# A change to a kernel

A Trainium2 kernel in raw Bass. Each change is traced through the code before it is run; then its result is given, and at the end why.

## The inputs

From the reference program:

~~~python
D_MODEL = 1024
BATCH = 1
SEQ = 256
DEPTH = 2
GRID_W = 64
CTX_LEN = 256
N_MIXERS = 3
MOD_CHUNKS = 6
NORM_EPS = 1e-6
SGU_CHUNK = 128
SGU_WIDTH = 2 * D_MODEL
SGU_GROUPS = 8
SGU_GROUP_DIM = SGU_WIDTH // SGU_GROUPS
POOL_WINDOWS = (2, 4, 8, 16)
POOL_WIDTH = D_MODEL
POOL_GROUPS = len(POOL_WINDOWS)
POOL_GROUP_DIM = POOL_WIDTH // POOL_GROUPS
HEAD_DIM = 128
N_Q_HEADS = D_MODEL // HEAD_DIM
N_KV_HEADS = 2
Q_PER_KV = N_Q_HEADS // N_KV_HEADS
AXIS_DIM = HEAD_DIM // 2
ROPE_THETA = 10000.0
ATTN_BLOCK = 128
PEER_HEADS = 8
PEER_KEYS = 128
PEER_EXPERTS = PEER_KEYS * PEER_KEYS
PEER_TOPK = 16
PEER_QDIM = 256
PEER_HALF = PEER_QDIM // 2
PEER_CHUNK = 128
kernel_name = 'hybrid_diffusion_sgu_pool_gqa_peer'
_drawn_inputs = setup_inputs
def setup_inputs(seed: int = 0) -> dict:
    key = jax.random.key(seed)
    ks = iter(jax.random.split(key, 32))
    def nrm(shape, scale):
        return jax.random.normal(next(ks), shape, jnp.float32) * scale
    d = D_MODEL
    n_sgu = len(range(0, DEPTH, N_MIXERS))
    n_pool = len(range(1, DEPTH, N_MIXERS))
    n_attn = len(range(2, DEPTH, N_MIXERS))
    qkv_w = (N_Q_HEADS + 2 * N_KV_HEADS) * HEAD_DIM
    return {
        'x': nrm((BATCH, SEQ, d), 1.0),
        'c': nrm((BATCH, d), 1.0),
        'ctx': nrm((BATCH, CTX_LEN, d), 1.0),
        'c_ctx': nrm((d,), 1.0),
        'ada_w': nrm((DEPTH, d, MOD_CHUNKS * d), 0.5 * d ** -0.5),
        'ada_b': nrm((DEPTH, MOD_CHUNKS * d), 0.02),
        'norm1_g': 1.0 + nrm((DEPTH, d), 0.05),
        'norm2_g': 1.0 + nrm((DEPTH, d), 0.05),
        'sgu_w_in': nrm((n_sgu, d, 2 * SGU_WIDTH), d ** -0.5),
        'sgu_v_gain': 1.0 + nrm((n_sgu, SGU_WIDTH), 0.05),
        'sgu_w_s': nrm((n_sgu, SGU_GROUPS, SGU_CHUNK, SGU_CHUNK), SGU_CHUNK ** -0.5),
        'sgu_b_s': 1.0 + nrm((n_sgu, SGU_GROUPS, SGU_CHUNK), 0.05),
        'sgu_w_out': nrm((n_sgu, SGU_WIDTH, d), SGU_WIDTH ** -0.5),
        'pool_w_in': nrm((n_pool, d, POOL_WIDTH), d ** -0.5),
        'pool_w_grp': nrm((n_pool, POOL_GROUPS, POOL_GROUP_DIM, POOL_GROUP_DIM), POOL_GROUP_DIM ** -0.5),
        'pool_scale': 1.0 + nrm((n_pool, POOL_WIDTH), 0.05),
        'pool_w_out': nrm((n_pool, POOL_WIDTH, d), POOL_WIDTH ** -0.5),
        'attn_w_qkv': nrm((n_attn, d, qkv_w), d ** -0.5),
        'attn_q_gain': 1.0 + nrm((n_attn, HEAD_DIM), 0.05),
        'attn_k_gain': 1.0 + nrm((n_attn, HEAD_DIM), 0.05),
        'attn_w_o': nrm((n_attn, N_Q_HEADS * HEAD_DIM, d), (N_Q_HEADS * HEAD_DIM) ** -0.5),
        'peer_w_q': nrm((DEPTH, d, PEER_HEADS * PEER_QDIM), d ** -0.5),
        'peer_k1': nrm((DEPTH, PEER_HEADS, PEER_KEYS, PEER_HALF), PEER_HALF ** -0.5),
        'peer_k2': nrm((DEPTH, PEER_HEADS, PEER_KEYS, PEER_HALF), PEER_HALF ** -0.5),
        'peer_u': nrm((DEPTH, PEER_EXPERTS, d), d ** -0.5),
        'peer_v': nrm((DEPTH, PEER_EXPERTS, d), PEER_HEADS ** -0.5),
        'final_gain': 1.0 + nrm((d,), 0.05),
    }
def setup_inputs(seed=0):
    import zlib
    import numpy as np
    out = dict(_drawn_inputs(seed))
    spreads = {}
    factors = {'norm2_g': 2.966, 'sgu_v_gain': 4.01, 'sgu_b_s': 4.168, 'pool_scale': 4.04}
    for name, (base, spread) in spreads.items():
        noise = np.random.default_rng([zlib.crc32(name.encode()), seed]).standard_normal(out[name].shape)
        drawn = base * np.exp(spread * noise) if base else spread * noise
        out[name] = __import__('jax').numpy.asarray(drawn.astype(out[name].dtype))
    for name, factor in factors.items():
        out[name] = (out[name] * factor).astype(out[name].dtype)
    return out
~~~

## The kernel

This version passes the check below. Parts that the changes do not touch are left out, as marked.

~~~python
from contextlib import ExitStack
import concourse.bass as bass
import numpy as np
from concourse import mybir
P = 128
D = 1024
KT = D // P
T = 256
TT = T // P
LAYERS = 2
CHUNKS = 6
EPS = 1e-6
SGU_W = 2048
SGU_FT = SGU_W // P
SGU_G = 8
# ... lines 16 to 18 left out
HK = HEADS * TOPK
# ... lines 20 to 22 left out
RAW = 4
BANKS = 4
HALF = 512
# ... lines 26 to 32 left out
BASE = {}
TOTAL = 0
for _name, _layer, _tiles in STREAM:
    BASE[_name, _layer] = TOTAL
    TOTAL += _tiles
def build(nc, xt_d, c_d, ada_d, adab_d, n1_d, n2_d, fg_d, w_in_d, vg_d, ws_d, bs_d, w_out_d, p_in_d, p_grp_d,
# ... lines 39 to 42 left out
    ds = bass.ds
# ... lines 44 to 50 left out
    with ctx:
        def sb(name, shape, dt=fp32, at=None):
            return (at or ctx).enter_context(nc.sbuf_tensor(name, shape, dt))
        def sem(name):
            return ctx.enter_context(nc.semaphore(name))
        XT = sb("XT", [P, KT, T])
        with ExitStack() as one:
            raw = [sb(f"raw{s}", [P, KT * P], at=one) for s in range(RAW)]
        wL = [sb(f"wL{s}", [P, KT * P], f32r) for s in range(RAW)]
        wH = [sb(f"wH{s}", [P, KT * P], f32r) for s in range(RAW)]
# ... lines 61 to 64 left out
        hH, hL = hX[:, :, 0, :], hX[:, :, 1, :]
# ... lines 66 to 89 left out
        eps = sb("eps", [P, 1])
        mean_w = sb("mean_w", [P, P])
        ident = sb("ident", [P, P])
        iota = sb("iota", [P, KEYS])
        tick = sb("tick", [P, 8])
        ssq = sb("ssq", [P, 8])
        ssum = sb("ssum", [P, TT])
        vstd = sb("vstd", [P, TT])
# ... lines 98 to 102 left out
        with ExitStack() as mix:
            UV = sb("UV", [P, 32, T], at=mix)
            gH = sb("gH", [P, SGU_FT, T], f32r, at=mix)
            gL = sb("gL", [P, SGU_FT, T], f32r, at=mix)
            vtok = sb("vtok", [P, TT, SGU_W], at=mix)
            sq = sb("sq", [P, KT, T], at=mix)
            hf = sb("hf", [P, KT, T], at=mix)
            bs = sb("bs", [P, SGU_G, P], at=mix)
            ws = sb("ws", [P, SGU_G, P], at=mix)
# ... lines 112 to 118 left out
        with ExitStack() as ad:
# ... lines 120 to 123 left out
            acc_s = sb("acc_s", [P, 3, D], at=ad)
# ... lines 125 to 133 left out
            S = sb("S", [P, TT, 2 * HEADS, KEYS], at=tk)
# ... lines 135 to 150 left out
        ring = [ctx.enter_context(nc.psum_tensor(f"ring{b}", [P, 512], fp32)) for b in range(BANKS)]
        O = [ctx.enter_context(nc.psum_tensor(f"O{b}", [P, 512], fp32)) for b in range(4)]
# ... lines 153 to 155 left out
        s_small = sem("s_small")
# ... lines 157 to 163 left out
        s_acc = sem("s_acc")
        s_modp = sem("s_modp")
        s_mod = sem("s_mod")
        s_raw = [sem(f"s_raw{x}") for x in range(RAW)]
        s_h = sem("s_h")
        s_l0 = sem("s_l0")
        s_l1 = sem("s_l1")
        s_low = sem("s_low")
        s_low_p = sem("s_low_p")
        s_pe = sem("s_pe")
        s_bank_a = sem("s_bank_a")
        s_bank_v = sem("s_bank_v")
        s_res = sem("s_res")
        s_sq = sem("s_sq")
        s_ms = sem("s_ms")
        s_std = sem("s_std")
# ... lines 180 to 191 stand in the diff
        s_vn = sem("s_vn")
        s_mixed = sem("s_mixed")
        s_sv = sem("s_sv")
        s_gf = sem("s_gf")
        s_gH = sem("s_gH")
        s_gL = sem("s_gL")
# ... lines 198 to 215 left out
        s_vstep = sem("s_vstep")
        s_out = sem("s_out")
        block = ctx.enter_context(nc.Block())
        def pool_bank(n):
            return (O[0], O[1], O[2], O[3], ring[2], ring[3], O[0], O[1])[n]
        def score_bank(b, tt):
            return O[2 * (b % 2) + tt]
# ... lines 223 to 228 stand in the diff
        FIRST, SMALL = 16 * len(first_loads), 16 * len(small_loads)
        NORMS = 2 * LAYERS + 1
        ADA_FRONT, ADA_U0, ADA_V0, ADA_U1 = 2 * KT, 5 * KT, 6 * KT, 11 * KT
        ADA_U = (ADA_U0, ADA_U1)
        ADA_END = 12 * KT
        ADA_SLOTS = tuple(s for s in range(12) if s % 3 < 2)
# ... lines 235 to 237 left out
        W_V, W_U, W_OUT = BASE["w_v", 0], BASE["w_u", 0], BASE["w_out", 0]
# ... lines 239 to 242 left out
        HALVES = (0, BASE["p_in", 1] - BASE["u", 0])
# ... lines 244 to 246 left out
        def _(sp):
            def load(src, base, i, s, first=False):
                if not first:
                    sp.wait_ge(s_pe, 4 * i + (base + s - 3))
                tile = src[s] if first else src[ds(4 * i + s, 1)]
                sp.dma_start(raw[s % RAW][:, :], tile).then_inc(s_raw[s % RAW], 16)
            def load_ada(place, m):
                sp.wait_ge(s_acc, m - len(place) + 1)
                sp.dma_start(place[m % len(place)][:, :], ada_d[m]).then_inc(s_ada[m % 4], 16)
            def load_ada_v(x, k):
                sp.wait_ge(s_acc, KT * x + (ADA_V0 + k - 3))
                sp.dma_start(ada_v[k % 4][:, :], ada_d[ds(KT * x + (ADA_V0 + k), 1)]).then_inc(s_ada[k % 4], 16)
            for dst, src in first_loads:
                sp.dma_start(dst, src).then_inc(s_first, 16)
            for m in range(ADA_FRONT):
                sp.dma_start(ada_f[m][:, :], ada_d[(m + KT) % ADA_FRONT]).then_inc(s_front[m], 16)
# ... lines 263 to 316 left out
            for p in range(4):
                sp.wait_ge(s_hf, p + 1)
                sp.dma_start(out_d[:, 2 * p:2 * p + 2, :], hf[:, 2 * p:2 * p + 2, :]).then_inc(s_out, 16)
            sp.wait_ge(s_out, 64)
        @block.gpsimd
        def _(pool):
            pool.memset(ident[:, :], 0.0).then_inc(s_const, 1)
            pool.memset(mean_w[:, :], 1.0 / D).then_inc(s_const, 1)
            pool.memset(eps[:, :], EPS).then_inc(s_const, 1)
# ... lines 326 to 328 left out
            pool.wait_ge(s_const, 5)
            pool.affine_select(out=ident[:, :], in_=ident[:, :], compare_op=ALU.not_equal, fill=1.0, base=0,
                               pattern=[[-1, P]], channel_multiplier=1).then_inc(s_const, 1)
            def low_second(base, i, s, n=1):
                pool.wait_ge(s_h, 4 * i + (base + s + 1))
                nc.gpsimd.tensor_tensor(wL[s % RAW][:, HALF:], raw[s % RAW][:, HALF:], wH[s % RAW][:, HALF:].bitcast(fp32),
# ... lines 335 to 342 stand in the diff
                nc.gpsimd.tensor_tensor(wL[s % RAW][:, :], raw[s % RAW][:, :], wH[s % RAW][:, :].bitcast(fp32),
                                        ALU.subtract).then_inc(s_low_p, 1)
            for layer in range(LAYERS):
                base, end = (0, BASE["p_in", 1])[layer], BASE["u", layer]
                if layer == 0:
                    front_low(0)
# ... lines 349 to 358 left out
                if layer == 0:
                    pool.wait_ge(s_h, BASE["p_in", 1] + 3)
                    pool.wait_ge(s_acc, ADA_U1)
                    pool.dma_start(UV[:, 0:8, :], p_grp_d).then_inc(s_late, 16)
                    pool.wait_ge(s_pe, BASE["v", 0] + 116)
# ... lines 364 to 366 left out
        def _(act):
            def split_high(base, i, s):
                act.wait_ge(s_raw[s % RAW], 16 * i + (base + s) // 4 * 16 + 16)
                nc.scalar.activation(wH[s % RAW][:, :], raw[s % RAW][:, :], ACT.Copy).then_inc(s_h, 1)
            def ahead(base, i, s):
                split_high(base, i, s + 3)
            def square(j):
                return nc.scalar.activation(sq[:, j, :], XT[:, j, :], ACT.Square).then_inc(s_sq, 1)
            def root(n):
                act.wait_ge(s_ms, n + 1)
                for tt in range(TT):
                    nc.scalar.activation(std[:, tt:tt + 1], O[tt][:, 0:1], ACT.Sqrt, bias=eps[:, :]).then_inc(s_std, 1)
# ... lines 379 to 386 stand in the diff
                if n < NORMS - 1:
                    for k in range(KT):
# ... lines 389 to 394 stand in the diff
            def warm():
                nc.scalar.activation(tick[:, 6:7], eps[:, :], ACT.Gelu)
            def warm_root():
                nc.scalar.activation(tick[:, 6:7], eps[:, :], ACT.Sqrt)
            act.wait_ge(s_first, FIRST)
            nc.scalar.activation(csT[:, :], csT[:, :], ACT.Silu).then_inc(s_silu, 1)
            act.wait_ge(s_const, 6)
            warm_root()
            act.wait_ge(s_x, 16)
            for j in range(KT):
                square(j)
            act.wait_ge(s_const, 6)
            norm(0)
# ... lines 408 to 440 stand in the diff
                            if 0 < 2 * j + kk < 15:
                                ahead(W_OUT, j // 2, 2 * (j % 2) + kk)
                            if j == 0 and kk:
                                warm_root()
                        if j:
                            act.wait_ge(s_bank_v, 4 + j)
# ... lines 447 to 449 left out
                else:
# ... lines 451 to 456 left out
                    for j in range(KT):
                        ahead(base, j // 4, j % 4)
                        act.wait_ge(s_pe, base + j + 1)
# ... lines 460 to 558 left out
                for tt in range(TT):
                    nc.scalar.activation(otok[:, tt, 0:512], O[2 * tt][:, :], ACT.Copy).then_inc(s_oc_a, 1)
                act.wait_ge(s_pe, base + EXP_TILES)
                nc.scalar.activation(otok[:, 1, 512:1024], O[3][:, :], ACT.Copy).then_inc(s_oc_a, 1)
# ... lines 563 to 567 left out
        def _(dve):
            steps = [0]
            def step(ins):
                steps[0] += 1
                ins.then_inc(s_vstep, 1)
                return steps[0]
            def after(n):
                dve.wait_ge(s_vstep, n)
            def low_first(base, i, s, n=1):
                width = D if base < W_OUT and base + 4 * i + s < W_OUT else HALF
# ... lines 578 to 587 stand in the diff
                                        ALU.subtract).then_inc(s_low, 1)
            def ahead(base, i, s):
                low_first(base, i, s + 2)
            def ahead_whole(base, i, s):
                low_tile(base, i, s + 2)
            def add_ada(sums, x, tile, m, k):
                a, w = sums[:, x, :], csT[:, k:k + 1]
                if k == 0:
                    nc.vector.tensor_scalar(a, tile[:, :], w, None, ALU.mult).then_inc(s_acc, 1)
                else:
                    dve.wait_ge(s_acc, m)
                    nc.vector.scalar_tensor_tensor(a, tile[:, :], w, a, ALU.mult, ALU.add).then_inc(s_acc, 1)
# ... lines 600 to 602 left out
            def ada_tile(place, sums, x, m):
                dve.wait_ge(s_ada[m % 4], 16 * ((m - ADA_FRONT) // 4 + 1))
                add_ada(sums, x, place[m % len(place)], m, m % KT)
            def ada_tile_v(x, k):
                dve.wait_ge(s_ada[k % 4], 32 * x + 16 * ((ADA_V0 - ADA_FRONT + k) // 4 + 1))
                a, t, w = acc_v[:, ds(x, 1), :].rearrange("p a d -> p (a d)"), ada_v[k % 4][:, :], csT[:, k:k + 1]
                if k == 0:
                    nc.vector.tensor_scalar(a, t, w, None, ALU.mult).then_inc(s_acc, 1)
                else:
                    dve.wait_ge(s_acc, KT * x + (ADA_V0 + k))
                    nc.vector.scalar_tensor_tensor(a, t, w, a, ALU.mult, ALU.add).then_inc(s_acc, 1)
            def modulations(n, chunks, bank, norms, unit=None):
                lo, hi = chunks[0] * KT, (chunks[-1] + 1) * KT
                dve.wait_ge(s_modp, n)
                last = step(nc.vector.tensor_tensor(mod[:, lo:hi], bank[:, 0:hi - lo], adab[:, lo:hi], ALU.add))
                after(last)
                if unit is not None:
                    last = step(nc.vector.tensor_scalar(mod[:, lo:hi], mod[:, lo:hi], unit, None, ALU.mult))
                for m in norms:
                    gain = (n1, n2)[m % 2]
                    last = step(nc.vector.scalar_tensor_tensor(gs[:, m, :], modcol(m // 2, 3 * (m % 2) + 1), 1.0,
                                                               gain[:, m // 2 * KT:m // 2 * KT + KT], ALU.add, ALU.mult))
                after(last)
                nc.vector.memset(tick[:, 0:1], 0.0).then_inc(s_mod, 1)
# ... lines 627 to 636 left out
            def norm(n):
# ... lines 638 to 641 left out
                if n == NORMS - 1:
                    for k in range(KT):
                        ins = nc.vector.scalar_tensor_tensor(hf[:, k, :], XT[:, k, :], fg[:, k:k + 1], O[2][:, 0:T], ALU.mult,
# ... lines 645 to 664 left out
            def window_ready(g):
# ... lines 666 to 669 left out
                half = float(1 << g)
# ... lines 671 to 676 left out
            nc.vector.memset(tick[:, 2:3], 0.0).then_inc(s_bank_a, 4)
# ... lines 678 to 681 left out
            modulations(1, (1,), O[3], (0,))
            for m in range(KT + 3, ADA_FRONT):
                ada_front(m)
                if m == ADA_FRONT - 2:
                    inverse_root(0)
            dve.wait_ge(s_x, 16)
            dve.wait_ge(s_rstd, 1)
# ... lines 689 to 706 stand in the diff
                    def gate_tile(f):
                        dve.wait_ge(s_mixed, f + 1)
                        g = f // (SGU_FT // SGU_G)
                        nc.vector.scalar_tensor_tensor(
                            hf[:, f % 8, :].rearrange("p (c t) -> p c t", c=TT),
                            O[f % 4][:, 0:T].rearrange("p (c t) -> p c t", c=TT), vg[:, f:f + 1],
                            bs[:, g:g + 1, :].to_broadcast([P, TT, P]), ALU.mult, ALU.add).then_inc(s_sv, 1)
                    def gate_by(f):
                        dve.wait_ge(s_sv, f + 1)
                        dve.wait_ge(s_bank_a, 4 + SGU_FT + f + 1)
                        nc.vector.tensor_tensor(UV[:, SGU_FT + f, :], hf[:, f % 8, :], UV[:, f, :], ALU.mult)\
                            .then_inc(s_gf, 1)
                    def gated_low(f):
                        dve.wait_ge(s_gH, f + 1)
                        nc.vector.tensor_tensor(gL[:, f, :], UV[:, SGU_FT + f, :], gH[:, f, :].bitcast(fp32),
                                                ALU.subtract).then_inc(s_gL, 1)
                    for t in range(16):
                        ahead(W_U, t // 4, t % 4)
# ... lines 725 to 760 stand in the diff
                                ahead(W_OUT, j // 2, 2 * (j % 2) + s)
                            if 2 * j + s - 1 in ADA_W_OUT:
                                ada_tile(ada_o, acc_s, 2, m)
                                m += 1
                        dve.wait_ge(s_pe, W_OUT + 4 * (j // 2) + 3 + j % 2)
                        residual(0, 2, j, ring[j % 4]).then_inc(s_bank_v, 1)
                else:
                    base = BASE["p_in", 1]
                    W = PAD + T + PAD
# ... lines 770 to 773 left out
                    def pooled_low(n):
                        dve.wait_ge(s_gH, SGU_FT + n + 1)
                        f = POOL_ORDER[n]
                        nc.vector.scalar_tensor_tensor(gL[:, n, :], pool_bank(n)[:, 0:T], ps[:, f:f + 1],
                                                       gH[:, n, :].bitcast(fp32), ALU.mult, ALU.subtract).then_inc(s_gL, 1)
                    def pool(j):
# ... lines 780 to 784 left out
                        lo, hi, cur = 1, W - 1, 0
                        for m in range(1, g + 1):
                            r = 1 << (m - 1)
                            lo, hi = lo + r, hi - r
# ... lines 789 to 794 left out
                        nc.vector.tensor_tensor(pooled, pooled, z2[:, :, PAD:PAD + T], ALU.subtract).then_inc(s_pooled, 1)
# ... lines 796 to 826 left out
                def best_keys(m):
                    tt, j = m // 4 % 2, m // 8 * 4 + m % 4
# ... lines 829 to 836 left out
                def topk_step(n):
# ... lines 838 to 841 left out
                    elif n < 39:
                        tt, h = (n - 23) // 8, (n - 23) % 8
# ... lines 844 to 867 left out
                    elif n < 65:
                        group, part = (n - 41) // 3, (n - 41) % 3
                        tt, side, hh = group // 4, group // 2 % 2, group % 2
                        half = HK // 2
# ... lines 872 to 1038 left out
                dve.wait_ge(s_pe, base + EXP_TILES)
                nc.vector.tensor_copy(otok[:, 0, 512:1024], O[1][:, :]).then_inc(s_oc_v, 1)
                for j in range(KT):
                    if j % 2 == 0:
                        dve.wait_ge(s_ot, layer * 4 + j // 2 + 1)
                    residual(layer, 5, j, ring[j // 2], j % 2).then_inc(s_res, 1)
# ... lines 1045 to 1048 left out
        def _(pe):
            mm = nc.tensor.matmul
            def tile_product(base, i, s, bank, xH, xL, k0=0, first=True, last=True, pairs=None, whole=None, by_pool=None):
                if whole is not None:
                    pe.wait_ge(s_low, 4 * i + (base - WHOLE[whole] + s + 1))
                if by_pool is not None:
                    pe.wait_ge(s_low_p, 4 * i + (base - BY_POOL[by_pool] + s + 1))
                for k in range(KT):
                    if whole is None and by_pool is None and k % 4 == 0 and (k == 0 or base >= W_OUT):
                        pe.wait_ge((s_l0, s_l1)[k // 4], 4 * i + (base - HALVES[base >= BASE["p_in", 1]] + s + 1))
                    if pairs and k % 2 == 0:
                        pe.wait_ge(pairs[0], pairs[1] + pairs[2] * (k // 2 + 1))
                    a, b = wH[s % RAW][:, k * P:k * P + P], wL[s % RAW][:, k * P:k * P + P]
                    mm(bank[:, 0:T], a, xH[:, k0 + k, :], start=(first and k == 0), stop=False)
                    mm(bank[:, 0:T], a, xL[:, k0 + k, :], start=False, stop=False)
                    ins = mm(bank[:, 0:T], b, xH[:, k0 + k, :], start=False, stop=(last and k == KT - 1))
                ins.then_inc(s_pe, 1)
            def first_tiles(base, n, emptied, before, count):
                def high(t, k):
                    mm(ring[t][:, 0:T], wH[t][:, k * P:k * P + P], hH[:, k, :], start=(k == 0), stop=False)
                    mm(ring[t][:, 0:T], wL[t][:, k * P:k * P + P], hH[:, k, :], start=False, stop=False)
                def low(t, k):
                    ins = mm(ring[t][:, 0:T], wH[t][:, k * P:k * P + P], hL[:, k, :], start=False, stop=(k == KT - 1))
# ... lines 1072 to 1081 stand in the diff
                    if k % 4 == 0:
                        weights(k // 4, 2)
                    pe.wait_ge(s_hH, KT * n + k + 1)
                    for t in range(2):
                        high(t, k)
                    if count > 2 and k > 3:
                        if k == 4:
                            weights(0, 3)
                        high(2, k - 4)
                        low(2, k - 4)
                    pe.wait_ge(s_hin, KT * n + k + 1)
                    for t in range(2):
                        low(t, k)
                if count > 2:
                    weights(1, 3)
# ... lines 1097 to 1102 stand in the diff
                with pe.Fori(lo // 4, (tiles if hi is None else hi) // 4) as i:
                    for s in range(4):
                        pe.wait_ge(emptied, 4 * i + (before + s + 1))
                        tile_product(base, i, s, ring[s], hH, hL, **made)
            def mean(n, j):
                pe.wait_ge(s_sq, KT * n + j + 1)
                for tt in range(TT):
                    ins = mm(O[tt][:, 0:1], sq[:, j, tt * P:tt * P + P], mean_w[:, 0:1], start=(j == 0), stop=(j == KT - 1))
                if j == KT - 1:
                    ins.then_inc(s_ms, 1)
            def spread(n):
                pe.wait_ge(s_inv, n + 1)
                for tt in range(TT):
                    ins = mm(O[2][:, tt * P:tt * P + P], inv[:, tt:tt + 1].to_broadcast([P, P]), ident[:, :],
                             start=True, stop=True)
                ins.then_inc(s_rstd, 1)
            def keep_clock(n, bank=None):
                for _ in range(n):
                    mm((ring[3] if bank is None else bank)[:, 0:P], mean_w[:, :], ident[:, :], start=True, stop=True)
            def modulations(sums, lo, hi, summed, bank, signal=True):
                pe.wait_ge(s_acc, summed)
                for x in range(lo, hi):
                    for j in range(KT):
                        at = KT * (x - lo) + j
                        ins = mm(bank[:, at:at + 1], sums[:, x, j * P:j * P + P], ones[:, :], start=True, stop=True)
                if signal:
                    ins.then_inc(s_modp, 1)
            def mix_tile(f):
                if f == 0:
                    pe.wait_ge(s_vn, TT)
                if f >= 4:
# ... lines 1134 to 1140 stand in the diff
                pe.wait_ge(s_pooled, n // 2 + 1)
                if n == 3:
                    pe.wait_ge(s_mod, 7)
                if n in (4, 5):
                    pe.wait_ge(s_bank_v, 4 + KT + n + 3)
                if n > 5:
                    pe.wait_ge(s_gL, SGU_FT + n - 5)
                wg = UV[:, 0:8, :].rearrange("p a b -> p (a b)")
                for kk in range(2):
                    at, k = (2 * f + kk) * P, f // 2 * 2 + kk
                    ins = mm(pool_bank(n)[:, 0:T], wg[:, at:at + P], vtok[:, 0, k * T:k * T + T],
                             start=(kk == 0), stop=(kk == 1))
                ins.then_inc(s_pg, 1)
            def scores(layer, j):
                pe.wait_ge(s_bank_a, 4 + ACT_EVACS + ACT_PER_LAYER * layer + j + 1)
# ... lines 1156 to 1158 left out
                for tt in range(TT):
                    ins = mm(score_bank(b, tt)[:, j % 4 * P:j % 4 * P + P], UV[:, j, tt * P:tt * P + P],
                             keys[:, j % 2, j // 2, :], start=True, stop=True)
                    if j % 4 == 3:
                        ins.then_inc(s_sc, 1)
            pe.wait_ge(s_const, 6)
            pe.wait_ge(s_acc, 4)
# ... lines 1166 to 1169 left out
            keep_clock(6)
            pe.wait_ge(s_acc, ADA_FRONT - 3)
            keep_clock(5)
            spread(0)
            keep_clock(2)
            modulations(acc_f, 1, 2, ADA_FRONT, O[3][:, KT:])
# ... lines 1176 to 1217 stand in the diff
                                     pairs=(s_gL, KT * kk, 2) if t in (0, 2) else None)
                        if kk and i:
                            mean(1, j - 2)
                        if t == 13:
                            pe.wait_ge(s_sv, SGU_FT)
                            modulations(acc_s, 2, 3, ADA_U0, O[3])
                else:
                    first_tiles(BASE["p_in", 1], 2, s_bank_v, KT, 3)
# ... lines 1226 to 1228 left out
                            tile_product(BASE["p_in", 1], j // 4, j % 4, ring[j % 4], hH, hL)
# ... lines 1230 to 1265 left out
                def grids(i, x, band):
                    pe.wait_ge(s_one, 2 * i + ((2 * layer + band) * NGRP + x + 1))
                    for t in range(GRP):
                        grid = (O, ring)[band][x][:, t * BAND:(t + 1) * BAND]
                        for part in range(2):
                            ins = mm(grid, oneB[x][:, t, :], oneA[x][:, t, part, :], start=(part == 0), stop=(part == 1))
# ... lines 1272 to 1275 left out
                for a in range(3):
                    for tt in range(TT):
                        ins = nc.tensor.transpose(O[a][:, tt * P:tt * P + P], sel[:, a, tt, :], ident[:, :])
# ... lines 1279 to 1287 left out
                def wide_product(base, i, s, bank):
                    pe.wait_ge(s_low, 4 * i + (base - WHOLE[layer] + s + 1))
                    for k in range(KT):
                        mm(bank[:, :], wH[s][:, k * P:k * P + P], hX[:, k, :, :].rearrange("p two t -> p (two t)"),
                           start=(k == 0), stop=False)
                        ins = mm(bank[:, 0:T], wL[s][:, k * P:k * P + P], hH[:, k, :], start=False, stop=(k == KT - 1))
# ... lines 1294 to 1310 left out
                def values(i, s, first=False, last=False):
                    pe.wait_ge(s_gL2, 4 * i + (layer * EXP_TILES + s + 1))
                    pe.wait_ge(s_low, 4 * i + (base - WHOLE[layer] + s + 1))
                    for half in range(2):
                        high = wH[s][:, half * HALF:half * HALF + HALF]
                        low = wL[s][:, half * HALF:half * HALF + HALF]
                        for tt in range(TT):
# ... lines 1318 to 1322 left out
                            ins = mm(o[:, :], b, high, start=False, stop=last)
# ... lines 1324 to 1347 left out
                if layer == 0:
                    pe.wait_ge(s_mod, 6)
                    keep_clock(4, ring[3])
                for j in range(KT):
                    if j == 0:
                        pe.wait_ge(s_oc_a, (TT + 1) * layer + TT)
                    if j == 4:
                        pe.wait_ge(s_oc_a, (TT + 1) * (layer + 1))
                        pe.wait_ge(s_oc_v, layer + 1)
                    for tt in range(TT):
                        ins = nc.tensor.transpose(ring[j // 2][:, (j % 2) * T + tt * P:(j % 2) * T + tt * P + P],
                                                  otok[:, tt, j * P:j * P + P], ident[:, :])
                    if j % 2:
                        ins.then_inc(s_ot, 1)
# ... lines 1362 to 1368 left out
def tiles_of(w, n_in):
    n = w.shape[-1]
    w = w.reshape(n_in, KT, P, n // P, P).transpose(3, 0, 2, 1, 4)
    return np.ascontiguousarray(w.reshape(n // P * n_in, P, KT * P))
def kernel(**inputs):
    import concourse.bacc as bacc
    from concourse.bass_utils import run_bass_kernel_spmd
# ... lines 1376 to 1381 stand in the diff
        "ada": np.ascontiguousarray(a["ada_w"].reshape(LAYERS, KT, P, CHUNKS, D).transpose(0, 3, 1, 2, 4)
                                    .reshape(LAYERS * CHUNKS * KT, P, D)),
        "adab": cols(a["ada_b"]),
# ... lines 1385 to 1391 stand in the diff
        "w_out": np.ascontiguousarray(tiles_of(a["sgu_w_out"][0], 2).reshape(KT // 2, 2, 2, P, D)
                                      .transpose(0, 2, 1, 3, 4).reshape(2 * KT, P, D)),
        "p_in": tiles_of(a["pool_w_in"][0], 1)[POOL_ORDER],
        "p_grp": np.ascontiguousarray(
            a["pool_w_grp"][0].reshape(PG, 2, P, 2, P).transpose(2, 0, 3, 1, 4).reshape(P, 8, T)),
        "ps": cols(a["pool_scale"]),
        "p_out": tiles_of(a["pool_w_out"][0].reshape(KT, P, D)[POOL_ORDER].reshape(D, D), 1),
# ... lines 1399 to 1412 left out
~~~

## The check

Each version is built for the chip and then run in the instruction-level simulator with its race detector on. The run must end, and the outputs must be finite and agree with the reference within bounds. A version can fail by a data race, a semaphore race, a deadlock, NaN or inf, wrong values, a read of memory that it has not written, or a refusal by the build. The simulator fills memory that was never written with NaN and refuses most reads of bytes that still belong to an earlier tile. The race detector takes semaphore waits and drains, with what follows from them, as order. Queue order serves between TensorE's matmuls and transposes, except in the row-tile case below; on another engine it does not order a compute instruction's write after an earlier compute instruction's read, whatever the distance. It also counts as data races, when nothing orders them, two engines on one PSUM bank and 32-partition quadrant, reads included; two matmuls from different row tiles of one tiling mode into one bank and quadrant; and two Pool instructions in which different Q7 cores both read or both write the same 16 partitions, the cores being counted from each operand's start partition. A wait on an engine's compute instruction covers its earlier compute instructions. Most reads of SBUF or PSUM bytes last written under another tensor's name are refused, padding included.

## Change 1, to the kernel above

~~~diff
--- before.py
+++ after.py
@@ -180,12 +180,10 @@
         s_inv = sem("s_inv")
         s_rstd = sem("s_rstd")
         s_first_l = sem("s_first_l")
-        s_first_r = sem("s_first_r")
         s_xn = sem("s_xn")
         s_hf = sem("s_hf")
         s_hH = sem("s_hH")
         s_hin = sem("s_hin")
-        s_vt = sem("s_vt")
         s_vc = sem("s_vc")
         s_ssq = sem("s_ssq")
         s_vstd = sem("s_vstd")
@@ -223,6 +221,10 @@
         def modcol(layer, chunk, j=0, n=KT):
             at = (layer * CHUNKS + chunk) * KT + j
             return mod[:, at:at + n]
+        wsn = sq[:, :, :].rearrange("p a b -> p (a b)").rearrange("p (c n) -> p c n", c=TT)
+        MIX_AT = {3: (0, 1), 4: (2, 3), 5: (4, 5), 6: (6, 7), 8: (8, 9), 10: (10, 11), 12: (12, 13), 14: (14, 15)}
+        HIGH_AT = {8: (0, 1), 9: (2, 3), 10: (4, 5), 11: (6, 7), 12: (8,), 13: (9, 10), 14: (11,), 15: (12, 13)}
+        LOW_AT = {9: (0, 1), 10: (2, 3), 11: (4, 5), 12: (6, 7), 13: (8,), 14: (9, 10), 15: (11,)}
         first_loads = [(csT[:, :], c_d), (adab[:, :], adab_d), (n1[:, :], n1_d)]
         small_loads = [(n2[:, :], n2_d), (fg[:, :], fg_d), (vg[:, :], vg_d), (ps[:, :], ps_d), (bs[:, :, :], bs_d),
                        (ws[:, :, :], ws_d)]
@@ -335,8 +337,9 @@
                                         ALU.subtract).then_inc(s_l1, n)
             def front_low(s):
                 pool.wait_ge(s_h, s + 1)
-                nc.gpsimd.tensor_tensor(wL[s][:, 0:HALF], raw[s][:, 0:HALF], wH[s][:, 0:HALF].bitcast(fp32),
-                                        ALU.subtract).then_inc(s_first_l, 1)
+                for at in (0, HALF):
+                    nc.gpsimd.tensor_tensor(wL[s][:, at:at + HALF], raw[s][:, at:at + HALF],
+                                            wH[s][:, at:at + HALF].bitcast(fp32), ALU.subtract).then_inc(s_first_l, 1)
             pool.wait_ge(s_acc, ADA_FRONT)
             def low_whole(base, i, s):
                 pool.wait_ge(s_h, 4 * i + (base + s + 1))
@@ -379,8 +382,8 @@
             def norm(n):
                 root(n)
                 if n == 0:
-                    for s in range(3):
-                        split_high(0, 0, s)
+                    split_high(W_V, 0, 0)
+                    split_high(W_V, 0, 1)
                     act.wait_ge(s_mod, 2)
                 elif n % 2:
                     split_high(BASE["w_q", n // 2], 0, 2)
@@ -389,6 +392,8 @@
                         act.wait_ge(s_xn, KT * n + k + 1)
                         nc.scalar.activation(hH[:, k, :], sq[:, k, :], ACT.Identity,
                                              bias=modcol(n // 2, 3 * (n % 2), k, 1)).then_inc(s_hH, 1)
+                        if n == 0 and k in (3, 7):
+                            split_high(W_V, 0, 2 + k // 4)
             def gated_high(f, count):
                 act.wait_ge(s_gf, count)
                 nc.scalar.activation(gH[:, f, :], UV[:, SGU_FT + f, :], ACT.Copy).then_inc(s_gH, 1)
@@ -408,33 +413,36 @@
             for layer in range(LAYERS):
                 if layer == 0:
                     warm()
-                    with act.Fori(0, 16 // 4) as i:
-                        for s in range(4):
-                            ahead(W_V, i, s)
-                            act.wait_ge(s_pe, 4 * i + (W_V + s + 1))
-                            nc.scalar.activation(UV[:, ds(4 * i + (SGU_FT + s), 1), :], ring[s][:, 0:T], ACT.Gelu)\
-                                .then_inc(s_bank_a, 1)
+                    def tokens_out(g):
+                        act.wait_ge(s_pe, W_V + 4 * g + 4)
+                        for c in range(TT):
+                            nc.scalar.activation(vtok[:, c, g * HALF:g * HALF + HALF], ring[g % 2 * 2 + c][:, :], ACT.Gelu)\
+                                .then_inc(s_bank_a, 2)
+                        for c in range(TT):
+                            act.wait_ge(s_bank_a, 4 + 4 * g + 2 * c + 2)
+                            nc.scalar.activation((sq, hf)[c][:, 2 * g:2 * g + 2, :].rearrange("p a b -> p (a b)"),
+                                                 vtok[:, c, g * HALF:g * HALF + HALF], ACT.Square,
+                                                 accum_out=ssq[:, 4 * c + g:4 * c + g + 1]).then_inc(s_vc, 1)
+                    for t in range(1, 16):
+                        if t % 4 == 0:
+                            tokens_out(t // 4 - 1)
+                        ahead(W_V, t // 4, t % 4)
                     for t in range(16):
+                        if t == 0:
+                            tokens_out(3)
+                            act.wait_ge(s_ssq, 1)
+                            nc.scalar.activation(vstd[:, :], ssum[:, :], ACT.Sqrt, bias=eps[:, :], scale=1.0 / SGU_W)\
+                                .then_inc(s_vstd, 1)
                         ahead(W_U, t // 4, t % 4)
                         act.wait_ge(s_pe, W_U + t + 1)
                         nc.scalar.activation(UV[:, t, :], ring[t % 4][:, 0:T], ACT.Gelu).then_inc(s_bank_a, 1)
-                        if t < 8:
-                            c, f = t // 4, t % 4
-                            act.wait_ge(s_vt, t + 1)
-                            nc.scalar.activation(vtok[:, c, f * 512:f * 512 + 512], O[f][:, :], ACT.Copy)
-                            nc.scalar.activation((sq, hf)[c][:, 2 * f:2 * f + 2, :].rearrange("p a b -> p (a b)"), O[f][:, :], ACT.Square,
-                                                 accum_out=ssq[:, t:t + 1]).then_inc(s_vc, 1)
                         if t == 8:
-                            act.wait_ge(s_ssq, 1)
-                            nc.scalar.activation(vstd[:, :], ssum[:, :], ACT.Sqrt, bias=eps[:, :], scale=1.0 / SGU_W)\
-                                .then_inc(s_vstd, 1)
-                        if t > 10:
-                            for f in (2 * (t - 11), 2 * (t - 11) + 1):
-                                gated_high(f, f + 1)
-                    for f in range(10, SGU_FT):
-                        if f == 14:
-                            ahead(W_OUT, 0, 0)
-                        gated_high(f, f + 1)
+                            act.wait_ge(s_acc, ADA_FRONT + 2 * KT)
+                        for f in HIGH_AT.get(t, ()):
+                            gated_high(f, f + 1)
+                    gated_high(14, 15)
+                    ahead(W_OUT, 0, 0)
+                    gated_high(15, 16)
                     act.wait_ge(s_small, SMALL)
                     for j in range(KT):
                         for kk in range(2):
@@ -578,10 +586,6 @@
                 dve.wait_ge(s_h, 4 * i + (base + s + 1))
                 nc.vector.tensor_tensor(wL[s % RAW][:, 0:width], raw[s % RAW][:, 0:width],
                                         wH[s % RAW][:, 0:width].bitcast(fp32), ALU.subtract).then_inc(s_l0, n)
-            def front_rest(s):
-                dve.wait_ge(s_h, s + 1)
-                nc.vector.tensor_tensor(wL[s][:, HALF:], raw[s][:, HALF:], wH[s][:, HALF:].bitcast(fp32),
-                                        ALU.subtract).then_inc(s_first_r, 1)
             def low_tile(base, i, s):
                 dve.wait_ge(s_h, 4 * i + (base + s + 1))
                 nc.vector.tensor_tensor(wL[s % RAW][:, :], raw[s % RAW][:, :], wH[s % RAW][:, :].bitcast(fp32),
@@ -689,18 +693,19 @@
             for k in range(4):
                 scaled(0, k)
             modulations(2, (0,), O[3][:, KT:], ())
-            front_rest(0)
             for k in range(KT):
                 if k < 4:
                     scaled(0, k + 4)
                 low_h(0, k)
-                if k == 1:
-                    front_rest(1)
+                if k == 3:
+                    low_first(W_V, 0, 2, 3)
+            low_first(W_V, 0, 3)
             for layer in range(LAYERS):
                 if layer == 0:
                     m = ADA_FRONT
                     for t in range(16):
-                        low_first(W_V, t // 4, t % 4 + 2, 1 if t else 3)
+                        if t > 1:
+                            low_first(W_V, t // 4, t % 4 + 2)
                         if t in ADA_W_V:
                             ada_tile(ada_s, acc_s, m // KT - 2, m)
                             m += 1
@@ -725,36 +730,34 @@
                         if t < 8:
                             ada_tile(ada_s, acc_s, m // KT - 2, m)
                             m += 1
-                        if t == 7:
+                        if t == 0:
                             dve.wait_ge(s_vc, 8)
                             nc.vector.tensor_reduce(ssum[:, :], ssq[:, :].rearrange("p (c f) -> p c f", c=TT), AX.X,
                                                     ALU.add).then_inc(s_ssq, 1)
-                        if t == 8:
+                        if t == 1:
+                            dve.wait_ge(s_small, SMALL)
                             dve.wait_ge(s_vstd, 1)
                             after(step(nc.vector.reciprocal(ssum[:, :], vstd[:, :])))
                             for c in range(TT):
-                                nc.vector.tensor_scalar(vtok[:, c, :], vtok[:, c, :], ssum[:, c:c + 1], None, ALU.mult)\
-                                    .then_inc(s_vn, 1)
+                                nc.vector.tensor_scalar(wsn[:, c, :], ws[:, :, :].rearrange("p g t -> p (g t)"),
+                                                        ssum[:, c:c + 1], None, ALU.mult).then_inc(s_vn, 1)
                         if t == 10:
-                            dve.wait_ge(s_small, SMALL)
-                            modulations(3, (2, 3), O[3], ())
-                        if t > 9:
-                            f = 2 * (t - 10)
+                            modulations(3, (2, 3), O[3][:, T:], ())
+                        for f in MIX_AT.get(t, ()):
                             gate_tile(f)
-                            gate_tile(f + 1)
-                            gate_by(f)
-                            gate_by(f + 1)
-                        if t > 11:
-                            gated_low(2 * (t - 12))
-                            gated_low(2 * (t - 12) + 1)
-                    for f in range(12, SGU_FT):
-                        gate_tile(f)
-                        gate_by(f)
-                        gated_low(f - 4)
-                    for f in range(12, SGU_FT):
-                        if f == 13:
-                            ahead(W_OUT, 0, 0)
-                        gated_low(f)
+                        if t == 3:
+                            gate_by(0)
+                        if t > 2:
+                            gate_by(t - 2)
+                        for f in LOW_AT.get(t, ()):
+                            gated_low(f)
+                    gate_by(14)
+                    gated_low(12)
+                    gate_by(15)
+                    gated_low(13)
+                    ahead(W_OUT, 0, 0)
+                    gated_low(14)
+                    gated_low(15)
                     for j in range(KT):
                         for s in range(2):
                             if j or s:
@@ -1072,10 +1075,7 @@
                     if k == KT - 1:
                         ins.then_inc(s_pe, 1)
                 def weights(half, tiles):
-                    if n == 0:
-                        pe.wait_ge((s_first_l, s_first_r)[half], 2)
-                    else:
-                        pe.wait_ge((s_l0, s_l1)[half], base - HALVES[base >= BASE["p_in", 1]] + tiles)
+                    pe.wait_ge((s_l0, s_l1)[half], base - HALVES[base >= BASE["p_in", 1]] + tiles)
                 for t in range(count):
                     pe.wait_ge(emptied, before + t + 1)
                 for k in range(KT):
@@ -1097,6 +1097,30 @@
                     for k in range(4, KT):
                         high(2, k)
                         low(2, k)
+            def gate_part(g, s):
+                if g > 1 and s == 0:
+                    pe.wait_ge(s_bank_a, 4 * g)
+                if g:
+                    pe.wait_ge(s_l0, W_V + 4 * g + s + 1)
+                for kk in range(2):
+                    k = 2 * s + kk
+                    high, low = wH[s][:, kk * HALF:kk * HALF + HALF], wL[s][:, kk * HALF:kk * HALF + HALF]
+                    banks = ring[g % 2 * 2:g % 2 * 2 + TT]
+                    if g == 0:
+                        if k < 4:
+                            pe.wait_ge(s_first_l, k + 1)
+                        elif kk == 0:
+                            pe.wait_ge(s_l0, s + 1)
+                        pe.wait_ge(s_hH, k + 1)
+                    for tt in range(TT):
+                        a = hH[:, k, tt * P:tt * P + P]
+                        mm(banks[tt][:, :], a, high, start=(k == 0), stop=False)
+                        mm(banks[tt][:, :], a, low, start=False, stop=False)
+                    if g == 0:
+                        pe.wait_ge(s_hin, k + 1)
+                    for tt in range(TT):
+                        ins = mm(banks[tt][:, :], hL[:, k, tt * P:tt * P + P], high, start=False, stop=(k == KT - 1))
+                ins.then_inc(s_pe, 1)
             def stage(name, layer, emptied, before, lo=0, hi=None, **made):
                 base = BASE[name, layer]
                 tiles = {n: t for n, l, t in STREAM}[name]
@@ -1134,7 +1158,7 @@
                     pe.wait_ge(s_sv, f - 3)
                 for c in range(TT):
                     ins = mm(O[f % 4][:, c * P:c * P + P], vtok[:, c, f * P:f * P + P],
-                             ws[:, f // (SGU_FT // SGU_G), :], start=True, stop=True)
+                             wsn[:, c, f // (SGU_FT // SGU_G) * P:f // (SGU_FT // SGU_G) * P + P], start=True, stop=True)
                 ins.then_inc(s_mixed, 1)
             def group_product(n):
                 f = POOL_ORDER[n]
@@ -1176,42 +1200,22 @@
             keep_clock(4)
             for layer in range(LAYERS):
                 if layer == 0:
-                    first_tiles(W_V, 0, s_bank_a, 0, 2)
-                    for t in (2, 3):
-                        pe.wait_ge(s_bank_a, t + 1)
-                        tile_product(W_V, 0, t, ring[t], hH, hL)
-                    stage("w_v", 0, s_bank_a, 0, lo=4)
                     for t in range(16):
-                        pe.wait_ge(s_bank_a, 16 + t + 1)
+                        gate_part(t // 4, t % 4)
+                    for t in range(16):
+                        pe.wait_ge(s_bank_a, (16, 16, 18, 20)[t] if t < 4 else 16 + t + 1)
                         tile_product(W_U, t // 4, t % 4, ring[t % 4], hH, hL)
-                        if t < 8:
-                            c, f = t // 4, t % 4
-                            if t == 0:
-                                pe.wait_ge(s_bank_a, 4 + 16)
-                            if t >= 4:
-                                pe.wait_ge(s_vc, t - 3)
-                            for q in range(4):
-                                ins = nc.tensor.transpose(O[f][:, q * P:q * P + P],
-                                                          UV[:, SGU_FT + 4 * f + q, c * P:c * P + P], ident[:, :])
-                            ins.then_inc(s_vt, 1)
                         if t == 9:
-                            pe.wait_ge(s_vc, 8)
-                            modulations(acc_s, 0, 1, ADA_FRONT + 2 * KT, O[3], signal=False)
+                            modulations(acc_s, 0, 1, ADA_FRONT + 2 * KT, O[3][:, T:], signal=False)
                         if t == 10:
-                            modulations(acc_s, 1, 2, ADA_FRONT + 2 * KT, O[3][:, KT:])
-                            pe.wait_ge(s_small, SMALL)
-                        if t == 11:
-                            pe.wait_ge(s_mod, 3)
-                        if t > 9:
-                            mix_tile(2 * (t - 10))
-                            mix_tile(2 * (t - 10) + 1)
-                    pe.wait_ge(s_bank_a, 4 + 16 + 14)
-                    for f in range(12, SGU_FT):
-                        mix_tile(f)
-                        keep_clock(1, ring[1])
+                            modulations(acc_s, 1, 2, ADA_FRONT + 2 * KT, O[3][:, T + KT:])
+                        for f in MIX_AT.get(t, ()):
+                            mix_tile(f)
                     for t in range(2 * KT):
                         i, s = t // 4, t % 4
                         j, kk = 2 * i + s % 2, s // 2
+                        if t < 2:
+                            pe.wait_ge(s_bank_a, 4 + 16 + 13 + t)
                         if kk == 0:
                             pe.wait_ge(s_bank_v, j + 1)
                         tile_product(W_OUT, i, s, ring[j % 4], gH, gL, KT * kk, first=(kk == 0), last=(kk == 1),
@@ -1376,6 +1380,7 @@
     a = {k: np.asarray(v) for k, v in inputs.items()}
     def cols(w):
         return np.ascontiguousarray(w.reshape(-1, P).T)
+    w_gate = a["sgu_w_in"][0][:, SGU_W:].reshape(4, 2, P, 4, HALF).transpose(3, 0, 2, 1, 4).reshape(SGU_FT, P, KT * P)
     arrays = {
         "xt": np.ascontiguousarray(a["x"][0].reshape(T, KT, P).transpose(2, 1, 0)),
         "c": cols(a["c"]),
@@ -1385,7 +1390,7 @@
         "n1": cols(a["norm1_g"]),
         "n2": cols(a["norm2_g"]),
         "fg": cols(a["final_gain"]),
-        "w_in": tiles_of(a["sgu_w_in"][0], 1),
+        "w_in": np.concatenate([tiles_of(a["sgu_w_in"][0][:, :SGU_W], 1), w_gate]),
         "vg": cols(a["sgu_v_gain"]),
         "ws": np.ascontiguousarray(a["sgu_w_s"][0].transpose(2, 0, 1)),
         "bs": np.ascontiguousarray(np.broadcast_to(a["sgu_b_s"][0], (P, SGU_G, P))),
~~~

### Trace

1. Hunks in order.
- H1: `s_first_r` and `s_vt` removed.
- H2: `wsn` is a [P,2,1024] view of `sq`. Tables `MIX_AT`, `HIGH_AT`, `LOW_AT` added.
- H3: Pool `front_low` does two halves, `s_first_l` +1 each.
- H4, H5: ACT splits tiles 0 and 1 before the `hH` loop, tile 2 after k=3, tile 3 after k=7.
- H6: ACT `tokens_out(g)` does Gelu from `ring` into `vtok` (`s_bank_a` +2), Square into `sq`/`hf`, accumulator into `ssq`. Sqrt moves to t=0. `gated_high` follows `HIGH_AT`.
- H7, H8: DVE `front_rest` removed. `low_first` tiles 2 and 3 move earlier.
- H9: DVE `ssum` at t=0, `wsn` at t=1, modulations from `O[3][:, T:]`, gate steps reordered.
- H10 to H13: PE `gate_part`, `mix_tile` reads `wsn`, new waits, transposes removed.
- H14, H15: host layout `w_gate`.

2. Layout. `w_gate[4g+s][p, kk*512+n]` is row (2s+kk)*128+p, column 2048+512g+n, which matches `k = 2 * s + kk`. Each matmul has `hH[:, k, tt*P:...]` or `hL[:, k, tt*P:...]` as stationary and writes 512 fp32 columns, one bank. Both operands are f32r. `ssq` columns `4*c+g` match the `(c f)` reduce. Scaling `ws` per partition (source token) equals scaling `vtok` per token. The arithmetic is unchanged.

3. Front weights. `s_first_l` counts 1 to 4 for tiles 0 and 1, and PE waits `k + 1` for k<4. For k=4, `s_l0 >= 3` is met by `low_first(W_V, 0, 2, 3)`. For k=6, 4 is met by tile 3. The loop with `t > 1` covers tiles 4 to 17, so the total is unchanged. Is there a cycle? Tile 3's split itself waits for `s_raw[3]` only but stands behind k=7, which needs `s_xn` 8, and DVE's tile 2 waits `s_h >= 3`, given after k=3, which needs `s_xn` 4, both issued earlier. No cycle forms. The SP load of tile 3 and the call `front_low(1)` are in lines left out.

4. ACT W_V loop. At t=4, `tokens_out(0)` waits `s_pe >= 4`, and tiles 0 to 3 are already split. `ahead(t)` splits tile t+3 into slot (t+3)%4, whose load waited `s_pe >= t`, so the slot is free. At t=8, `s_pe >= 8` needs tiles up to 7, split at t=4. At t=12 and in `tokens_out(3)` the same holds, since tile 15 was split at t=12.

5. `s_bank_a` and ring reuse. It starts at 4, and group g leaves 6+4g and 8+4g. `gate_part(2,0)` waits 8, after both reads of ring 0 and 1. g=3 waits 12. W_U waits (16,16,18,20): group 2 ends at 16, group 3 frees ring 2 at 18 and ring 3 at 20. For t>=4, 17+t equals 21+(t-4), the Gelu of tile t-4. All thresholds used are values actually reached: the even ones below 20 and the unit steps above. The Square waits `4+4g+2c+2`, its own Gelu.

6. `wsn` in `sq`. The Square junk goes to `sq` and `hf`, and DVE waits `s_vc >= 8` at t=0 before writing `wsn` at t=1. Earlier readers of `sq` (`hH`, `low_h`) are covered through `s_pe`, which follows `s_hin`. The tensor name stays `sq`. `mix_tile(0)` waits `s_vn >= 2`. Later Squares into `sq` follow W_OUT products, which follow all mixes on PE.

7. `O[3]` now holds both mix outputs (columns 0:256 for f=3,7,11,15) and modulation sums (columns 256:272). The Trainium skill, "PSUM — Partial Sum Buffer", states that two engines on one bank and quadrant collide even at disjoint columns. The old code separated them with `s_vc` 8 and `pe.wait_ge(s_mod, 3)`. Both waits are removed, so each pair is tested.

8. PE write at t=9 against DVE `gate_tile(7)` (DVE t=6, reads `O[3]`). PE at t=8 runs `mix_tile(8)` and `mix_tile(9)`, waiting `s_sv >= 5` and `>= 6`, that is gate_tile(4) and (5). gate_tile(7) needs `s_sv >= 8`, so these do not cover it. The modulation itself has `pe.wait_ge(s_acc, summed)` with summed = 32. DVE's `m` reaches 32 through `ada_tile` for `t < 8`: the passing code needed 32 at the same point, so 32 arrives no later than t=7. If the last tile, m=31, comes at DVE t=7, it follows gate_tile(7) at t=6, and a wait on an engine's compute instruction covers its earlier compute instructions. `ADA_U0 = 40` is reached in W_OUT. `ADA_W_V` is left out, so this stays open. The pair closes on `s_l0` for tile W_U+9 (DVE t=7), which `tile_product` waits for at t=9 and which follows gate_tile(7) at t=6.

9. PE modulation at t=10, then `mix_tile(10)` and `mix_tile(11)`. `mix_tile(11)` writes `O[3][:, 0:256]` after `s_sv >= 8`. DVE at t=10 runs `modulations(3, ...)`: it waits `s_modp >= 3`, then reads `O[3][:, 256:272]`. Next come gate_tile(10), waiting `s_mixed >= 11`, and gate_tile(11), waiting 12. Is the DVE read ordered against the PE write of `mix_tile(11)`?
- PE before DVE: the read waits only on `s_modp`, incremented by the matmul before `mix_tile(10)`. `mix_tile(11)` comes later, so it is not covered.
- DVE before PE: PE's waits ahead of `mix_tile(11)` are `s_sv >= 7`, `s_sv >= 8` (gate_tile(7), DVE t=6), `s_acc >= 32` (DVE t<=7), `s_l0` for tile W_U+10 (DVE t=8) and `s_bank_a >= 27` (ACT Gelu at t=6). All of these precede DVE's t=10 read.
- The removed `pe.wait_ge(s_mod, 3)` stood at t=11, just ahead of the old `mix_tile(3)`, and closed exactly this pair. Nothing printed replaces it.

The PE write and the DVE read share bank `O[3]` and all four quadrants with no order either way. This is a data race under the check's bank rule.

10. PE writes at t=9 and 10 against later DVE reads: gate_tile(11) follows `s_mixed`, so it is ordered. The `start=True` flags clear bits only, and the data at 256:272 survives.

11. `gH` writes. `gated_high(0)` at ACT t=8 follows `s_acc >= 32`. PE's reads of `acc_s` at t=9 and 10 could overlap `gH` writes if the two alias. The `ad` allocations are partly left out, so this stays open.

12. Deadlock check. ACT t=8 needs `s_gf >= 2`, given at DVE t=3. ACT t=13 needs 11, given by `gate_by(10)` at DVE t=12. ACT t=15 needs 14, given by `gate_by(13)` at DVE t=15, which needs gate_tile(13) (t=12) and `s_bank_a >= 34` (ACT t=13). DVE `gated_low(11)` at t=15 needs ACT t=14. PE t=14 mixes need `s_sv >= 12`, from DVE t=10. No cycle appears. `hf[f%8]` reuse: gate_tile(8) at t=8 overwrites slot 0, read by gate_by(0) at t=3 on the same engine. Order comes only indirectly: gate_tile(9) and (8) precede any wait on `s_gH`, and `s_h` for tile W_U+10 comes from ACT t=7, before `gated_high(0)`. This is a second possible race, of the same class.

13. Forecast. No build refusal or earlier fault shows in the printed lines. The unordered `O[3]` pair of step 9 holds on every schedule, and the `hf` reuse of step 12 points the same way. The run is expected to stop on a data race during the W_U stage of layer 0.

Verdict before the run: it fails with a data race (chance of passing: 15 in 100).

### Result

The version failed with a data race.

~~~text
PsumBankConflict: PSUM bank conflict (core 0): DVE READ(O3) and the earlier PE WRITE(O3) both use PSUM bank 7, partitions 0-31, and nothing orders them: the earlier instruction is PE instruction #559 and engine DVE is only synchronized with PE instructions through #555.
Prior Instruction I-7848 :  PE Matmult out=[dt.float32@O3_set+128:[[512, 128], [1, 128]]] in=[dt.float32@sq_set+1664:[[2048, 128], [1, 128]], dt.float32@vtok_set+3456:[[4096, 128], [1, 128]]] start_tensor_calc=True stop_tensor_calc=True tile_size=(128, 128) tile_position=(0, 0)  update:S[s_mixed]++1
Current Instruction I-3359 : DVE TensorTensor wait:S[s_modp]>=3 out=[dt.float32@mod_set+16:[[96, 128], [1, 16]]] in=[dt.float32@O3_set+256:[[512, 128], [1, 16]], dt.float32@adab_set+16:[[96, 128], [1, 16]]] op=AluOpType.add  update:S[s_vstep]++1
~~~

## Trying a fix

Step 9 found this pair. PE #559 is `mix_tile(11)`, half c=1: `vtok` 3456 = 2048 + 11*128, `sq` 1664 = 1024 + 5*128. The DVE read is `modulations(3, ...)` at `O3` column 256. A repair can restore `s_mod >= 3` before `mix_tile(11)`, the next `O[3]` writer.

~~~diff
--- before.py
+++ after.py
@@ -1155,4 +1155,6 @@
                 if f == 0:
                     pe.wait_ge(s_vn, TT)
+                if f == 11:
+                    pe.wait_ge(s_mod, 3)
                 if f >= 4:
                     pe.wait_ge(s_sv, f - 3)
~~~

The third `s_mod` increment follows the DVE read and needs only `s_modp >= 3`, signalled before `mix_tile(10)`, so no cycle forms. `mix_tile(15)` is covered too. Step 12's `hf` pair is ordered: `gate_tile(8)` waits on a PE mix that follows the `s_l0` wait for W_U+8, given at DVE t=6, after `gate_by(0)`. The risk left is later W_OUT code and step 11's aliasing, likely harmless. Chance of passing: 85 in 100.

The patched version passed the check.

The run confirms that `pe.wait_ge(s_mod, 3)` ahead of `mix_tile(11)` orders the reported pair. The third `s_mod` increment needs more than `s_modp >= 3`: it also stands behind the DVE's earlier work, whose printed waits lead back to PE work of t=9 or before, so there is still no cycle. The patch cures the fault; the patched version was not run on a chip. It gives up the overlap of `mix_tile(11)` with the DVE modulation steps. The pair of step 8 rests on `s_l0` for tile W_U+9 (DVE t=7); `pe.wait_ge(s_sv, 8)` before the t=9 modulations would make it explicit.

## Why change 1 failed

The deciding rule comes from the Trainium skill, "PSUM — Partial Sum Buffer": two engines on one bank and quadrant collide even at disjoint columns, so moving the sums to `T:` keeps a mix from overwriting them but does not order the accesses. Before the change, `pe.wait_ge(s_mod, 3)` at t == 11 held every mix into `O[3]` that follows the sums until DVE had read them.

By that page a chip can raise `PSUM_COLLISION` and return wrong reads when the two overlap in time (not run).

The trace in hindsight. Step 9 decided it and named the reported pair; its counts hold.

Step 12's deadlock counts hold, but its `hf` claim is false: "This is a second possible race". `gate_by(5)` at t=7 waits `s_sv >= 6`, which is `gate_tile(5)` at t=5 and covers `gate_by(0)` and `gate_by(1)` at t=3, before `gate_tile(8)` at t=8. The patched version keeps these lines and passed. Step 13's "points the same way" falls with it.

Step 7 is false in one clause: "separated them with `s_vc` 8". That wait guarded ACT's reads of the transposes; `s_mod` 3 guarded the mixes.

Steps 3, 6, 8 and 11 rested on left-out lines. Step 11's doubt closes in the simulator only: the patched version keeps `HIGH_AT`. Step 8's pair is ordered, as the patched version leaves that pair alone and passed.

To carry over. When a change moves a PSUM result within a bank that another engine uses, or drops a wait there, check every pair of accesses by two different engines, reads included, to one quadrant of that bank for an order, since disjoint columns in one bank and quadrant still collide. Include the matmuls issued just after the one that signals.
